# A change to a kernel

A Trainium2 kernel in Tile. Each change is traced through the code before it is run; then its result is given, and at the end why.

## The inputs

From the reference program:

~~~python
D_MODEL = 2048
BATCH = 1
SEQ = 256
DEPTH = 1
DEC_BATCH = 8
DEC_SEQ = 8
PAST_LEN = 2048
PAGE_SIZE = 128
D_MIX = 2 * D_MODEL
GATE_WIDTH = D_MIX // 2
GATE_HEADS = 16
GATE_HEAD_DIM = GATE_WIDTH // GATE_HEADS
CHUNK = 128
SSM_WIDTH = D_MIX - GATE_WIDTH
SSM_HEAD_DIM = 64
SSM_HEADS = SSM_WIDTH // SSM_HEAD_DIM
SSM_GROUPS = 4
SSM_STATE = 128
SSM_CONV = 4
SSM_CHUNK = 128
SSM_CONV_DIM = SSM_WIDTH + 2 * SSM_GROUPS * SSM_STATE
IN_DIM = 2 * GATE_WIDTH + SSM_WIDTH + SSM_CONV_DIM + SSM_HEADS
D_FF = 11 * D_MODEL // 4
FFN_CONV = 3
EPS = 1e-6
kernel_name = "hybrid_chunkmlp_ssd_convffn_step"
_drawn_inputs = setup_inputs
def setup_inputs(seed: int = 0) -> dict:
    key = jax.random.key(seed)
    ks = jax.random.split(key, 32)
    nrm = jax.random.normal
    f32 = jnp.float32
    dt0 = jnp.exp(jax.random.uniform(ks[12], (DEPTH, SSM_HEADS), f32, np.log(1e-3), np.log(1e-1)))
    return {
        "x_prompt": nrm(ks[0], (BATCH, SEQ, D_MODEL), f32),
        "x_sample": nrm(ks[1], (DEC_BATCH, DEC_SEQ, D_MODEL), f32),
        "state_ssm": 0.1 * nrm(ks[2], (DEPTH, DEC_BATCH, SSM_HEADS, SSM_HEAD_DIM, SSM_STATE), f32),
        "state_ssm_conv": nrm(ks[3], (DEPTH, DEC_BATCH, SSM_CONV - 1, SSM_CONV_DIM), f32),
        "state_ffn_conv": nrm(ks[4], (DEPTH, DEC_BATCH, FFN_CONV - 1, 2 * D_FF), f32),
        "norm_mix_pre": 1.0 + 0.1 * nrm(ks[5], (DEPTH, D_MODEL), f32),
        "w_in": nrm(ks[6], (DEPTH, D_MODEL, IN_DIM), f32) * D_MODEL ** -0.5,
        "gate_ln_g": 1.0 + 0.1 * nrm(ks[7], (DEPTH, GATE_WIDTH), f32),
        "gate_ln_b": 0.01 * nrm(ks[8], (DEPTH, GATE_WIDTH), f32),
        "gate_w_s": nrm(ks[9], (DEPTH, GATE_HEADS, CHUNK, CHUNK), f32) * CHUNK ** -0.5,
        "gate_b_s": 1.0 + 0.1 * nrm(ks[10], (DEPTH, GATE_HEADS, CHUNK), f32),
        "ssm_conv_w": nrm(ks[11], (DEPTH, SSM_CONV, SSM_CONV_DIM), f32) * SSM_CONV ** -0.5,
        "ssm_conv_b": 0.01 * nrm(ks[13], (DEPTH, SSM_CONV_DIM), f32),
        "ssm_dt_bias": dt0 + jnp.log(-jnp.expm1(-dt0)),
        "ssm_a_log": jnp.log(jax.random.uniform(ks[14], (DEPTH, SSM_HEADS), f32, 1.0, 16.0)),
        "ssm_d": 1.0 + 0.1 * nrm(ks[15], (DEPTH, SSM_HEADS), f32),
        "ssm_norm_w": 1.0 + 0.1 * nrm(ks[16], (DEPTH, SSM_WIDTH), f32),
        "w_out": nrm(ks[17], (DEPTH, D_MIX, D_MODEL), f32) * D_MIX ** -0.5,
        "norm_mix_post": 1.0 + 0.1 * nrm(ks[18], (DEPTH, D_MODEL), f32),
        "norm_ffn_pre": 1.0 + 0.1 * nrm(ks[19], (DEPTH, D_MODEL), f32),
        "ffn_w_up": nrm(ks[20], (DEPTH, D_MODEL, 2 * D_FF), f32) * D_MODEL ** -0.5,
        "ffn_conv_w": nrm(ks[21], (DEPTH, FFN_CONV, 2 * D_FF), f32) * FFN_CONV ** -0.5,
        "ffn_conv_b": 0.01 * nrm(ks[22], (DEPTH, 2 * D_FF), f32),
        "ffn_w_down": nrm(ks[23], (DEPTH, D_FF, D_MODEL), f32) * D_FF ** -0.5,
        "norm_ffn_post": 1.0 + 0.1 * nrm(ks[24], (DEPTH, D_MODEL), f32),
    }
def setup_inputs(seed=0):
    import zlib
    import numpy as np
    out = dict(_drawn_inputs(seed))
    spreads = {}
    factors = {'gate_ln_b': 5.747, 'ssm_conv_b': 3.861, 'ffn_conv_b': 6.964}
    for name, (base, spread) in spreads.items():
        noise = np.random.default_rng([zlib.crc32(name.encode()), seed]).standard_normal(out[name].shape)
        drawn = base * np.exp(spread * noise) if base else spread * noise
        out[name] = __import__('jax').numpy.asarray(drawn.astype(out[name].dtype))
    for name, factor in factors.items():
        out[name] = (out[name] * factor).astype(out[name].dtype)
    return out
~~~

## The kernel

This version passes the check below. Parts that the changes do not touch are left out, as marked.

~~~python
from contextlib import ExitStack, contextmanager, nullcontext
from itertools import repeat
import concourse.bass as bass
import concourse.tile as tile
from concourse import mybir
from concourse._compat import with_exitstack
from concourse.masks import make_block_diagonal, make_identity, make_lower_triangular, make_upper_triangular
F32 = mybir.dt.float32
F32R = mybir.dt.float32r
I32 = mybir.dt.int32
AF = mybir.ActivationFunctionType
ALU = mybir.AluOpType
PSUM = bass.MemoryType.PSUM
DRAM = bass.MemoryType.DRAM
P = 128
NP = 256
NB, TS = 8, 8
NS = NB * TS
NT = NP + NS
D = 2048
KD = D // P
DFF = 5632
NF = DFF // P
NH = 32
EPS = 1e-6
EARLY = 10
D_COL = 4 * KD + 120 + 8 * NF
# ... lines 28 to 37 left out
):
# ... lines 39 to 41 left out
    cp = ctx.enter_context(tc.tile_pool(name="cp", bufs=1))
    dr = ctx.enter_context(tc.tile_pool(name="dr", bufs=1, space=DRAM))
    wp = ctx.enter_context(tc.tile_pool(name="wp", bufs=3))
    tp = ctx.enter_context(tc.tile_pool(name="tp", bufs=2))
    mm = ctx.enter_context(tc.tile_pool(name="mm", bufs=4, space=PSUM))
    ms = ctx.enter_context(tc.tile_pool(name="ms", bufs=4, space=PSUM))
    def misc(name):
        return ms.tile([P, 512], F32, tag="ms", name=name)
    ident = cp.tile([P, P], F32, name="ident")
    with tc.high_priority(offset=200000):
        make_identity(nc, ident)
    ones = cp.tile([P, P], F32, name="ones")
    with tc.high_priority(offset=300000):
        dve.memset(ones, 1.0)
        ps = misc("early")
        for _ in range(EARLY):
            pe.matmul(ps[:, :P], ones, ones, start=True, stop=True)
    upper = cp.tile([P, P], F32, name="upper")
    later = cp.tile([P, P], F32, name="later")
    bd2 = cp.tile([P, P], F32, name="bd2")
    bsel = cp.tile([P, 4], F32, name="bsel")
    upper_s = cp.tile([P, NS], F32, name="upper_s")
    cmask = cp.tile([P, NB, 32], F32, name="cmask")
    bd = bd2[:NS, :NS]
    def masks():
        make_upper_triangular(nc, upper, 1.0, diag=True)
        make_lower_triangular(nc, later, 1.0, diag=False)
        make_block_diagonal(nc, bd2, TS)
        for r in range(4):
            rs = slice(32 * r, 32 * r + 32)
            pool.tensor_copy(bsel[rs], bd2[rs, rs].rearrange("p (b t) -> p b t", b=4)[:, :, 0])
        for r in range(2):
            rs = slice(64 * r, 64 * r + 64)
            dve.tensor_tensor(out=upper_s[rs], in0=upper[rs, rs], in1=bd2[rs, rs], op=ALU.mult)
        pool.memset(cmask, 1.0)
        cm4 = cmask.rearrange("p (h b) i -> p h b i", h=2)
# ... lines 78 to 81 left out
    prm = cp.tile([P, cols.shape[1]], F32, name="prm")
    def col(i):
        return prm[:, i:i + 1]
    def first():
        return tc.high_priority(offset=200000)
    slab_load, split_after, both, rounded = [], [None], [], []
    def slab(src, half=0, begins=False):
        n = src.shape[2]
        with tc.high_priority(offset=100000):
            m = n * src.shape[1]
            if not half:
                both[:] = [wp.tile([P, 1024], F32 if i == 0 else F32R, tag=t, name=t, bufs=3) for i, t in enumerate(("wraw", "whi", "wlo"))]
# ... lines 94 to 102 left out
        def block(k, c, width=P):
            o = k * n + c * width
            return hi[:, o:o + width], lo[:, o:o + width]
        return block
    def by_tokens(ps, x, xs, w, halves, first, last, by_part=False):
        chunks = [(x[i][:, P * c:P * c + P], wi, ps[c][g], g) for c in range(2) for g in halves for i, wi in ((0, 0), (1, 0), (0, 1))]
        both_parts = [(xs, 0, ps[2][g], g) for g in halves]
        high = [(xs[:, :NS], 1, ps[2][g][:NS], g) for g in halves]
        if by_part:
            todo = [p for i in range(2) for p in chunks[i::3]] + both_parts + chunks[2::3] + high
        else:
            todo = chunks + [p for pair in (zip(high, both_parts) if last else zip(both_parts, high)) for p in pair]
        for at, (xi, wi, out, g) in enumerate(todo):
            begins, ends = (out.shape[0] == P and not any(p[2] is out for p in ps_) for ps_ in (todo[:at], todo[at + 1:]))
            made = pe.matmul(out, xi, w[g][wi], start=first and begins, stop=last and ends)
        part_last[:] = [made.ins]
    def banks(name):
        return [[pool_.tile([P, 512], F32, tag=tag, name=name) for _ in range(2)] for pool_, tag in ((mm, "mm"), (mm, "mm"), (ms, "ms"))]
    def accumulate(ps, w, xhi, xlo, first, last):
        whi, wlo = w
        pe.matmul(ps, whi, xhi, start=first, stop=False)
        pe.matmul(ps, whi, xlo, start=False, stop=False)
        return pe.matmul(ps, wlo, xhi, start=False, stop=last).ins
    def rows_of(w, k0, nk, c0, n):
        return w[k0 * P:(k0 + nk) * P, c0:c0 + n].rearrange("(k p) n -> p k n", p=P)
    hT, part_last = [None, None], []
    bg = []
    def tick():
        while bg:
            try:
                next(bg[0])
                return
            except StopIteration:
                bg.pop(0)
    def finish(task):
        while task in bg:
            tick()
    def project(w, c0, evac, width=512, spare=False, late=None, quiet=0, ready=None, after=None, ahead=1, rate=1, more=None, held=None):
        nb = width // P
        ps = [misc(f"ps_{c0}_{j}") if spare else mm.tile([P, 512], F32, tag="mm", name=f"ps_{c0}_{j}") for j in range(nb)]
# ... lines 143 to 190 left out
    def parts_of(nb):
        return (slice(0, P), slice(P, NT)) if nb == KD - 1 else (slice(0, NT),)
    def chunk_out(w, ck, hi, lo, begins, done=None, rate=1, apart=False):
        for nb in range(KD):
            if nb % 2 == 0:
                wb = slab(rows_of(w, 4 * ck, 4, P * nb, 256))
            ps = mm.tile([P, 512], F32, tag="mm", name=f"pd_{ck}_{nb}")
            for k in range(4):
                made = accumulate(ps[:, :NT], wb(k, nb % 2), hi[:, k, :], lo[:, k, :], k == 0, k == 3)
            with first():
                if begins:
                    act.copy(acc[:, nb, :], ps[:, :NT])
                else:
                    for ts in parts_of(nb) if apart else (slice(0, NT),):
                        added_last[:] = [dve.tensor_tensor(out=acc[:, nb, ts], in0=acc[:, nb, ts], in1=ps[:, ts], op=ALU.add).ins]
            if done is not None:
                done(nb)
            if nb % 2 == 1:
                for _ in range(rate):
                    tick()
        pd_last.append(made)
    def rsqrt_of(ss, scale, n, rows=P):
        v = tp.tile([P, n], F32, tag=f"rs_v{n}", name="rs_v")[:rows]
        r = tp.tile([P, n], F32, tag=f"rs_r{n}", name="rs_r", bufs=3)[:rows]
        t = tp.tile([P, n], F32, tag=f"rs_t{n}", name="rs_t")[:rows]
# ... lines 216 to 225 left out
    def rsqrt_by_root(rest, ps, scale, rows=P):
        v = tp.tile([P, 3], F32, tag="rs_v3", name="rs_v")[:rows]
        r = tp.tile([P, 3], F32, tag="rs_r3", name="rs_r", bufs=3)[:rows]
        t = tp.tile([P, 3], F32, tag="rs_t3", name="rs_t")[:rows]
        s = tp.tile([P, 3], F32, tag="rs_s3", name="rs_s")[:rows]
# ... lines 231 to 239 left out
    def token_sums(*sqs):
        ps = misc("tsum")
        for c, o in enumerate((0, P, NT - P)):
            for i, sq in enumerate(sqs):
                ins = pe.matmul(ps[:, c:c + 1], sq[:, o:o + P], ones[:, 0:1], start=i == 0, stop=i == len(sqs) - 1).ins
        sums_ins.append(ins)
        return ps[:, 0:3]
    def spread(r, out=None):
        ps = misc("spread")
        for c, o in ((2, NT - P), (0, 0), (1, P)):
            spread_ins.append(pe.transpose(ps[:, o:o + P], r[:, c:c + 1].to_broadcast([P, P]), ident).ins)
        if out is not None:
            act.copy(out, ps[:, :NT])
        return ps[:, :NT]
    def add_square(total, x, begins, adder=pool, place=("sq", 2)):
        if begins:
            act.activation(total, x, AF.Square)
        else:
            sq = tp.tile([P, NT], F32, tag=place[0], name="sq", bufs=place[1])
            act.activation(sq, x, AF.Square)
            adder.tensor_tensor(out=total, in0=total, in1=sq, op=ALU.add)
    def squares_of(total):
        one, held = [], []
        def step(nb):
            if nb < KD - 3:
                add_square(total, acc[:, nb, :], nb == 0)
                if nb == 0:
                    act.activation(tp.tile([P, 1], F32, name="root_there", bufs=1), total[:, 0:1], AF.Sqrt)
                return
            with first():
                if nb < KD - 1:
                    held.append(misc("sq_ps")[:, :NT])
                else:
                    one.append(tp.tile([P, NT], F32, tag="sq", name="sq", bufs=2))
# ... lines 274 to 278 left out
    dacs_d = dr.tile([NH, NT + NS], F32, name="dacs_d")
    tot_d = dr.tile([NH, NB], F32, name="tot_d")
    hp = ctx.enter_context(tc.tile_pool(name="hp", bufs=1))
    hT[0] = hp.tile([P, KD, NT], F32R, tag="h_hi", name="h_hi")
    hT[1] = hp.tile([P, KD, NT], F32R, tag="h_lo", name="h_lo")
    r1 = hp.tile([P, NT], F32, name="r1")
    acc = hp.tile([P, KD, NT], F32, name="acc_mix")
    d_col = prm[:, D_COL:D_COL + 16]
    bias_bc = cp.tile([P, NH], F32, name="bias_bc")
    a_bc = cp.tile([P, NH], F32, name="a_bc")
    prm_at = dict(zip(("norm", "sc", "fw0", "fw1", "fw2", "fb"),
                      ((0, KD, 2 * KD, 3 * KD), (4 * KD, 4 * KD + 96), *((4 * KD + 120 + 2 * NF * i,) for i in range(4)))))
    sst = cp.tile([P, 24, NB, 3], F32, name="sst")
    behind_r1, func_ins = [], []
    def params():
        with tc.issue_after(slab_load[-1]):
            sp.dma_start(prm, cols)
            sp.dma_start(sst, sconv)
    def with_r1_there():
        there = tp.tile([P, 1], F32, name="r1_there")
        behind_r1.append(pool.tensor_copy(there, r1[:, 0:1]).ins)
    def scaled(ps, func, out):
        ev = tp.tile([P, NT], F32, tag="pv", name="ev", bufs=4)
        with first():
            dve.tensor_tensor(out=ev, in0=ps[:, :NT], in1=r1, op=ALU.mult)
        func_ins.append(act.activation(out, ev, func).ins)
    def split(hi, lo, x, scale=None):
        if scale is None:
            act.copy(hi, x)
            made = dve.tensor_tensor(out=lo, in0=x, in1=hi.bitcast(F32), op=ALU.subtract)
        else:
            act.activation(hi, x, AF.Copy, scale=scale)
            made = dve.scalar_tensor_tensor(out=lo, in0=x, scalar=scale, in1=hi.bitcast(F32), op0=ALU.mult, op1=ALU.subtract)
        return made.ins
    def out_parts(pool_, name):
        return (pool_.tile([P, 4, NT], F32R, tag=f"{name}hi", name=f"{name}hi"),
                pool_.tile([P, 4, NT], F32R, tag=f"{name}lo", name=f"{name}lo"))
    TOK = ((0, P), (P, P), (NP, NS))
    def by_token(ps, x, c):
        pe.transpose(ps, x[:, P * c:P * c + P], ident)
    def fourfold(out, x, i):
        act.copy(out.rearrange("p k (q t) -> p k q t", q=4), x[:, :, NP + 32 * i:NP + 32 * i + 32].unsqueeze(2).to_broadcast([P, 4, 4, 32]))
        return out
    with ExitStack() as mctx:
        op = mctx.enter_context(tc.tile_pool(name="op", bufs=1))
        bT = op.tile([P, 4, NT], F32, name="bT")
        cT = op.tile([P, 4, NT], F32, name="cT")
        pts = op.tile([P, 24, 3], F32, name="pts")
        LP = 347
        def conv_proj(c0, k0, out, *room):
            def evac(j, ps):
# ... lines 330 to 332 left out
                else:
                    pad = op.tile([P, LP], F32, tag="pad", name="pad", bufs=3)
# ... lines 335 to 342 left out
                t = op.tile([P, LP], F32, tag="cv", name="cv", bufs=2)
# ... lines 344 to 355 left out
        def heads_in(g, *room):
            xs = op.tile([P, 4, NT], F32, tag="xs", name="xs", bufs=2)
            conv_proj(X0 + 512 * g, 4 * g, lambda j: xs[:, j, :], *room)
            return xs
        dt = op.tile([P, 5, NH], F32, name="dt")
        sums = op.tile([P, 3, NH], F32, name="sums")
        dec = op.tile([P, 5, NH], F32, name="dec")
        ed = op.tile([P, 4, 4], F32, name="ed")
        tote = op.tile([P, NH, NB], F32, name="tote")
        ps_dt = []
        def dt_columns(s):
            with tc.high_priority(offset=100000):
                raw = wp.tile([P, 1024], F32, tag="wraw", name="wraw_dt", bufs=3)
                sp.dma_start(raw.rearrange("p (k n) -> p k n", n=P), rows_of(w_in, 8 * s, 8, DT0 - 96, P))
            dve.tensor_tensor(out=w_dt[:, 8 * s:8 * s + 8], in0=raw.rearrange("p (k n) -> p k n", n=P)[:, :, 96:],
                              in1=pre[:, 8 * s:8 * s + 8].unsqueeze(2).to_broadcast([P, 8, NH]), op=ALU.mult)
        def dt_products():
            ps_dt.append(misc("ps_dt"))
            for kt in range(KD):
                q = slice(32 * (kt % 4), 32 * (kt % 4) + 32)
                pe.matmul(ps_dt[0][q, :NT], w_dt[:, kt], xf[:, kt, :], start=kt < 4, stop=kt >= KD - 4, tile_position=(0, q.start))
        def steps():
            dtf = op.tile([P, NT + NS + 2 * P], F32, tag="dtf", name="dtf", bufs=1)
            dve.tensor_tensor(out=dtf[:, :NT], in0=ps_dt[0][:, :NT], in1=r1, op=ALU.mult)
            pool.tensor_copy(dtf[:, NT:NT + NS], dtf[:, NP:NT])
            for i in range(2):
                pool.tensor_copy(dtf[:, (3 + i) * P:(4 + i) * P].rearrange("p (q t) -> p q t", q=4),
                                 dtf[:, NP + 32 * i:NP + 32 * i + 32].unsqueeze(1).to_broadcast([P, 4, 32]))
            yield
            ps = misc("dt_ps")
            for c in range(5):
                pe.matmul(ps[:, NH * c:NH * c + NH], dtf[:, P * c:P * c + P], sums[:, 0], start=True, stop=True)
            H5 = 5 * NH
            dve.tensor_tensor(out=dt, in0=ps[:, :H5].rearrange("p (c h) -> p c h", c=5),
                              in1=bias_bc.unsqueeze(1).to_broadcast([P, 5, NH]), op=ALU.add)
            e = op.tile([P, 5, NH], F32, name="sp_e")
            q = dec
            z2 = tp.tile([P, NT], F32, tag="pv", name="sp_z2", bufs=4)[:, :5 * NH].rearrange("p (c h) -> p c h", c=5)
# ... lines 394 to 397 left out
            dve.tensor_tensor(out=e, in0=e, in1=q, op=ALU.mult)
            dve.tensor_tensor(out=z2, in0=e, in1=e, op=ALU.mult)
            dve.tensor_scalar(out=q, in0=z2, scalar1=2.0 / 17, scalar2=2.0 / 15, op0=ALU.mult, op1=ALU.add)
            for n in (13, 11, 9, 7, 5, 3, 1):
                dve.tensor_tensor(out=q, in0=q, in1=z2, op=ALU.mult)
                dve.tensor_scalar(out=q, in0=q, scalar1=2.0 / n, scalar2=None, op0=ALU.add)
            yield
            dve.tensor_tensor(out=q, in0=q, in1=e, op=ALU.mult)
            dve.scalar_tensor_tensor(out=dt, in0=dt, scalar=0.0, in1=q, op0=ALU.max, op1=ALU.add)
            da = e
            ea = a_bc
            act.activation(ea, a_bc, AF.Exp)
            dve.scalar_tensor_tensor(out=da, in0=dt, scalar=-1.0, in1=ea.unsqueeze(1).to_broadcast([P, 5, NH]),
                                     op0=ALU.mult, op1=ALU.mult)
            for _ in range(5):
                yield
            pool.memset(sums[:, 2], -3e38)
            ps = misc("cs_ps")
            for c in range(2):
                pe.matmul(ps[:, NH * c:NH * c + NH], upper, da[:, c], start=True, stop=True)
            for r in range(2):
                pe.matmul(ps[64 * r:64 * r + 64, 2 * NH:3 * NH], upper_s[:NS], da[:NS, 2], start=True, stop=True, tile_position=(0, 64 * r))
            dve.tensor_copy(sums[:, 0:2].rearrange("p c h -> p (c h)"), ps[:, :2 * NH])
            n4 = sums[:, 2].rearrange("p (g r i) -> p g r i", g=4, r=2)
            p4 = ps[:, 2 * NH:3 * NH].rearrange("p (g r i) -> p g r i", g=4, r=2)
            for r in range(2):
                x_at, s_at = slice(64 - 64 * r, P - 64 * r), slice(64 * r, 64 * r + 64)
                dve.tensor_copy(n4[x_at, :, r], p4[x_at, :, r])
                act.activation(ed[s_at], p4[s_at, :, r], AF.Exp)
            yield
            ps = misc("csT_ps")
            for c in range(2):
                pe.matmul(ps[:NH, P * c:P * c + P], da[:, c], upper, start=True, stop=True)
            pe.matmul(ps[:NH, NP:NT], da[:NS, 2], upper_s[:NS], start=True, stop=True)
            dacsT = op.tile([P, NT + NS + 2 * P], F32, tag="dtf", name="dacsT", bufs=1)[:, :NT + NS]
            dve.tensor_copy(dacsT[:NH, NS:], ps[:NH, :NT])
            dve.tensor_copy(dacsT[:NH, :NS], ps[:NH, NP:NT])
            sp.dma_start(dacs_d, dacsT[:NH])
            totc = op.tile([NH, NB], F32, name="totc")
            dve.tensor_copy(totc, dacsT[:NH, :NS].rearrange("p (b t) -> p b t", b=NB)[:, :, TS - 1])
            sp.dma_start(tot_d, totc)
            yield
            ps = misc("dec_ps")
            for c in range(2):
                pe.matmul(ps[:, NH * c:NH * c + NH], later, da[:, c], start=True, stop=True)
            pe.matmul(ps[:, 2 * NH:3 * NH], ones, da[:, 1], start=True, stop=True)
            later_s = tp.tile([P, NT], F32, tag="pv", name="later_s", bufs=4)[:NS, :2 * P].rearrange("p (r q t) -> p r q t", r=2, q=4)
            for r in range(2):
                rs = slice(32 * r, 32 * r + 32)
                pool.tensor_tensor(out=later_s[:, r], in0=later[:NS, rs].unsqueeze(1).to_broadcast([NS, 4, 32]),
                                   in1=bd[:, rs].unsqueeze(1).to_broadcast([NS, 4, 32]), op=ALU.mult)
                pe.matmul(ps[:, (3 + r) * NH:(4 + r) * NH], later_s[:, r].rearrange("p q t -> p (q t)"), da[:NS, 2],
                          start=True, stop=True)
            act.activation(dec.rearrange("p c h -> p (c h)"), ps[:, :H5], AF.Exp)
            dve.tensor_tensor(out=dt[:, 3:5], in0=dt[:, 3:5], in1=dec[:, 3:5], op=ALU.mult)
            sp.dma_start(tote, tot_d.unsqueeze(0).broadcast_to([P, NH, NB]))
            act.activation(tote, tote, AF.Exp)
        with tc.tile_pool(name="gp", bufs=1) as gp:
            vt = gp.tile([P, 3, D], F32, name="vt")
            flat = vt.rearrange("p c d -> p (c d)")
            pre = flat[:, :KD]
            xf = flat[:, KD:KD + KD * NT].rearrange("p (k n) -> p k n", n=NT)
            masks()
            wS = gp.tile([P, 4, NB, TS], F32, name="wS")
            pool.memset(wS[NS:], 0.0)
            held = gp.tile([P, 1], F32, name="held")
            def load_x(k, n):
                cs = slice(KD + NT * k if k else 0, KD + NT * (k + n))
                act.dma_start(flat[:, cs], xT[:, cs])
            with tc.high_priority(offset=300000):
                for k, n in ((0, 1), (1, 1), (2, 2), (4, 2)):
                    load_x(k, n)
                    if k == 1:
                        act.activation(held, ones[:, 0:1], AF.Square)
            x_split = []
            def x_ready(k0, nk):
                with tc.high_priority(offset=100000), tc.issue_after(rounded[0]) if rounded else nullcontext():
                    for kt in range(k0, k0 + nk):
                        x = xf[:, kt, :]
                        x_split.append(act.activation(hT[0][:, kt, :], x, AF.Copy, scale=pre[:, kt:kt + 1]).ins)
                        dve.scalar_tensor_tensor(out=hT[1][:, kt, :], in0=x, scalar=pre[:, kt:kt + 1],
                                                 in1=hT[0][:, kt, :].bitcast(F32), op0=ALU.mult, op1=ALU.subtract)
                        if kt % 2 == 0 and kt < 10:
                            with tc.issue_after(x_split[-1]):
                                load_x(kt + 6, 2)
                        for i in range(2):
                            dve.tensor_copy(xs_two[kt // 8][:, kt % 8, NS * i:NS * i + NS], hT[i][:, kt, NP:])
            def x_squares(kt):
                sq = acc[:, kt:kt + 2, :]
                act.activation(sq, xf[:, kt:kt + 2, :], AF.Square)
                if kt:
                    dve.tensor_tensor(out=acc[:, 0:2, :], in0=acc[:, 0:2, :], in1=sq, op=ALU.add)
            def root():
                dve.tensor_tensor(out=acc[:, 0, :], in0=acc[:, 0, :], in1=acc[:, 1, :], op=ALU.add)
                ps = misc("tsum")
                for c in range(2):
                    pe.matmul(ps[:, c:c + 1], acc[:, 0, P * c:P * c + P], ones[:, 0:1], start=True, stop=True)
                for h in range(2):
                    pe.matmul(ps[64 * h:64 * h + 64, 2:3], acc[:, 0, NP:NT], ones[:, 0:1], start=True, stop=True, tile_position=(0, 64 * h))
                return rsqrt_of(ps[:, 0:3], 1.0 / D, 3)
            w_dt = op.tile([P, 4, NT], F32, tag="xs", name="w_dt", bufs=2).rearrange("p j n -> p (j n)")[:, :KD * NH]\
                .rearrange("p (k n) -> p k n", n=NH)
            xs_two = [gp.tile([P, 4, NT], F32R, tag="vf", name="xs_two", bufs=2).rearrange("p j n -> p (j n)")[:, :8 * P]
                      .rearrange("p (k n) -> p k n", n=P) for _ in range(2)]
            for n in range(2):
                ps = banks("ps_v")
                for kt in range(KD):
# ... lines 505 to 530 left out
                    if n == 1 and kt == 4:
                        params()
                        for q in range(4):
                            rs = slice(32 * q, 32 * q + 32)
                            pool.tensor_copy(sums[rs, 0], ident[rs, rs])
                        tasks = steps()
                        next(tasks)
# ... lines 538 to 542 left out
                with first():
                    for c, g in ((0, 0), (0, 1), (1, 0), (1, 1), (2, 0), (2, 1)):
                        at, src = slice(0, NS if c == 2 else P), ps[c][g]
                        if c == 2:
                            src = acc[:, 2 + 2 * g:4 + 2 * g, :].rearrange("p k n -> p (k n)")[:NS, :512]
# ... lines 548 to 553 left out
            def layer_norm():
                mv = gp.tile([P, 3, 2], F32, name="mv")
                pool.memset(mv, 1.0)
                for c, (o, n) in enumerate(TOK):
                    st = gp.tile([P, 4, 6], F32, tag="bn", name="bn", bufs=2)
# ... lines 559 to 564 left out
                def load(q):
                    cs = slice(512 * q, 512 * q + 512)
                    for name, src in (("lg", gate_ln_g), ("lb", gate_ln_b)):
                        rows.append(gp.tile([P, 512], F32, tag=name, name=name, bufs=2))
                        with tc.issue_after(behind_r1[0]):
                            pool.dma_start(rows[-1], src[0:1, cs].broadcast_to([P, 512]))
# ... lines 571 to 583 left out
            def gate_up(g):
                uf = gp.tile([P, 4, NT], F32, tag="vf", name="uf", bufs=2)
                project(w_in, U0 + 512 * g, lambda j, ps: scaled(ps, AF.Gelu, uf[:, j, :]))
                return uf
            def gate_mix(g, uf, res):
                wT = gp.tile([P, 4, P], F32, tag="wT", name="wT", bufs=1)
                w8 = gp.tile([NS, 4, TS], F32, tag="w8", name="w8", bufs=1)
                bs = gp.tile([P, 4, P], F32, tag="bs", name="bs", bufs=1)
# ... lines 592 to 596 left out
                with tc.issue_after(rsqrt_ins[1]):
                    dve.tensor_tensor(out=wT, in0=wT, in1=upper.unsqueeze(1).to_broadcast([P, 4, P]), op=ALU.mult)
                    for j in range(4):
                        dve.tensor_tensor(out=wS[:NS, j], in0=w8[:, j].unsqueeze(1).to_broadcast([NS, NB, TS]),
                                          in1=upper_s[:NS].rearrange("p (b t) -> p b t", b=NB), op=ALU.mult)
                yield
                hi, lo = out_parts(hp, "o")
                res += hi, lo
                for j in range(4):
                    fs = slice(512 * g + P * j, 512 * g + P * j + P)
                    ps = misc("sg")
                    for c in range(2):
                        pe.matmul(ps[:, P * c:P * c + P], vt[:, c, fs], wT[:, j, :], start=True, stop=True)
                    pe.matmul(ps[:, NP:NT], vt[:, 2, fs], wS[:, j].rearrange("p b t -> p (b t)"), start=True, stop=True)
                    s = tp.tile([P, NT], F32, tag="ev", name="s", bufs=2)
                    dve.tensor_tensor(out=s[:, :NP].rearrange("p (c t) -> p c t", c=2),
                                      in0=ps[:, :NP].rearrange("p (c t) -> p c t", c=2),
                                      in1=bs[:, j, :].unsqueeze(1).to_broadcast([P, 2, P]), op=ALU.add)
                    dve.tensor_tensor(out=s[:, NP:].rearrange("p (b t) -> p b t", b=NB),
                                      in0=ps[:, NP:NT].rearrange("p (b t) -> p b t", b=NB),
                                      in1=bs[:, j, :TS].unsqueeze(1).to_broadcast([P, NB, TS]), op=ALU.add)
                    dve.tensor_tensor(out=s, in0=s, in1=uf[:, j, :], op=ALU.mult)
                    split(hi[:, j, :], lo[:, j, :], s)
# ... lines 620 to 623 left out
            rooms = [gp.tile([P, 4, NT], F32, tag="vf", name="room", bufs=2) for _ in range(2)]
# ... lines 625 to 640 left out
        with tc.tile_pool(name="sd", bufs=1) as sd:
            btok = sd.tile([P, 2, 512], F32, name="btok")
            bsp = sd.tile([P, 2, 512], F32R, name="bsp")
            shared = op.tile([P, NT + NS + 2 * P], F32, tag="dtf", name="cb_cms", bufs=1)
# ... lines 645 to 647 left out
            for c in range(4):
                ps = misc("bt_ps")
                b4 = bT if c < 2 else fourfold(sd.tile([P, 4, P], F32, tag="xde", name="b4", bufs=2), bT, c - 2)
# ... lines 651 to 654 left out
                else:
                    b = bsp[:, c - 2]
                    act.copy(b, ps)
                    for rs in (slice(32, 64), slice(96, P)):
                        dve.tensor_tensor(out=b[rs], in0=ps[rs], in1=b[rs].bitcast(F32), op=ALU.subtract)
            def by_head(ap):
                return ap.rearrange("p (h d) -> p h d", d=64)
            x_of = {0: x0}
            rest = []
            def idle_products(ps, n):
                for _ in range(n):
                    ins = pe.matmul(ps, bsp[:, 0, :P], bsp[:, 0, :], start=True, stop=True).ins
                return ins
            def ssd(g):
                xs = x_of[g]
                h0 = 8 * g
                bs = slice(P * g, P * g + P)
                def load_state(i):
                    st = [sd.tile([P, 512], F32, tag="st", name="st", bufs=6) for _ in range(2)]
                    for h in range(2):
                        sp.dma_start(st[h], state_ssm[4 * h + i, g])
                    return st
                def load_sums(j):
                    cs = sd.tile([P, 2, NT], F32, tag="cs", name="cs", bufs=3)
                    o = NS * (j // 2)
                    sp.dma_start(cs, dacs_d[h0 + 2 * j:h0 + 2 * j + 2, o:o + NT].unsqueeze(0).broadcast_to([P, 2, NT]))
                    return cs
                sts = [load_state(i) for i in range(3)]
                xdt = sd.tile([P, 3, 512], F32, tag="xdt", name="xdt", bufs=1)
                def times(out, ps, c, at=slice(0, P), h=slice(0, 8)):
                    n = h.stop - h.start
                    dve.tensor_tensor(out=by_head(out), in0=by_head(ps),
                                      in1=dt[at, c, h0 + h.start:h0 + h.stop].unsqueeze(2).to_broadcast([at.stop - at.start, n, 64]), op=ALU.mult)
                xsp = sd.tile([P, 2, 512], F32R, tag="xsp", name="xsp", bufs=1)
                def decayed(i, c):
                    xde = sd.tile([P, 512], F32, tag="xde", name="xde", bufs=2)
                    pool.tensor_tensor(out=by_head(xde), in0=by_head(xdt[:, c, :]),
                                       in1=dec[:, i, h0:h0 + 8].unsqueeze(2).to_broadcast([P, 8, 64]), op=ALU.mult)
                    return xde
                def x_of_samples(i):
                    ps = misc("xt_ps")
                    x4 = fourfold(sd.tile([P, 4, P], F32, tag="xde", name="x4", bufs=2), xs, i)
                    for j in range(4):
                        by_token(ps[:, P * j:P * j + P], x4[:, j], 0)
                    xq = sd.tile([P, 512], F32, tag="xde", name="xq", bufs=2)
                    times(xq, ps, 3 + i)
                    act.copy(xsp[:, i], xq)
                    dve.tensor_tensor(out=xsp[64:, i], in0=xq[64:], in1=xsp[64:, i].bitcast(F32), op=ALU.subtract)
                    for r in range(2):
                        at = slice(64 - 64 * r + 32 * i, 96 - 64 * r + 32 * i)
                        times(xdt[at, 2, 256 * r:256 * r + 256], ps[at, 256 * r:256 * r + 256], 2, at, slice(4 * r, 4 * r + 4))
                for c in range(2):
                    ps = misc("xt_ps")
# ... lines 708 to 713 left out
                for c in range(2):
                    pe.matmul(ps[:, P * c:P * c + P], bT[:, g, P * c:P * c + P], cT[:, g, P * c:P * c + P],
                              start=True, stop=True)
                for r in range(2):
                    pe.matmul(ps[64 * r:64 * r + 64, NP:NT], bT[:, g, NP:NT], cT[:, g, NP:NT], start=True, stop=True,
                              tile_position=(0, 64 * r))
                dve.tensor_tensor(out=cb[:, NS:NT].rearrange("p (c t) -> p c t", c=2),
                                  in0=ps[:, :NP].rearrange("p (c t) -> p c t", c=2),
                                  in1=upper.unsqueeze(1).to_broadcast([P, 2, P]), op=ALU.mult)
                dve.tensor_tensor(out=cb[NS:, :NS], in0=ps[NS:, NP:NT], in1=upper_s[NS:], op=ALU.mult)
                dve.tensor_tensor(out=cb[:NS, NT:], in0=ps[:NS, NP:NT], in1=upper_s[:NS], op=ALU.mult)
                yield
                for hb in range(2):
                    dve.tensor_tensor(out=cms[:, 4 * hb:4 * hb + 4], in0=cmask[:, 4 * hb:4 * hb + 4],
                                      in1=cT[:, g, NP + 32 * hb:NP + 32 * hb + 32].unsqueeze(1).to_broadcast([P, 4, 32]),
                                      op=ALU.mult)
                x_of_samples(0)
                yield
                ps = misc("s1_ps")
                pe.matmul(ps, btok[:, 0, bs], x0d, start=True, stop=True)
                s1 = sd.tile([P, 512], F32, tag="s1", name="s1", bufs=1)
                act.copy(s1, ps)
                ps_yo = misc("yo_ps")
                def with_c(i, st):
                    for r in range(2):
                        for h in range(2):
                            row = 64 * r + 32 * h
                            pe.matmul(ps_yo[row:row + 32, :256], cms[:, 4 * h + i, :], st[h][:, 256 * r:256 * r + 256],
                                      start=i == 0, stop=i == 3, tile_position=(0, row))
                def picked(i):
                    bm = sd.tile([P, 2, P], F32R, tag="bm", name="bm", bufs=2)
                    act.activation(bm, bsp[:, :, bs].bitcast(F32), AF.Copy, scale=bsel[:, i:i + 1])
                    return bm
                def shrunk(i, st):
                    with first():
                        for h in range(2):
                            pool.tensor_tensor(out=by_head(st[h]), in0=by_head(st[h]),
                                               in1=tote[:, h0:h0 + 8, 4 * h + i:4 * h + i + 1].to_broadcast([P, 8, 64]), op=ALU.mult)
                def grown(st, bm):
                    for h in range(2):
                        ps = misc("up_ps")
                        made = pe.matmul(ps, bm[:, h], xsp[:, h], start=True, stop=True)
                        with first():
                            dve.tensor_tensor(out=st[h], in0=st[h], in1=ps, op=ALU.add)
                    return made.ins
                def store_state(i, st, by=act):
                    for h in range(2):
                        by.dma_start(o_ssm_s[4 * h + i, g], st[h])
                def yo_to_xdt():
                    for r in range(2):
                        at = slice(64 * r, 64 * r + 64)
                        dve.tensor_tensor(out=by_head(xdt[at, 2, 256 * r:256 * r + 256]), in0=by_head(ps_yo[at, :256]),
                                          in1=ed[at, g, :].unsqueeze(2).to_broadcast([64, 4, 64]), op=ALU.mult)
                bms = {}
                def begin(i):
                    with_c(i, sts[i])
                    bms[i] = picked(i)
                    shrunk(i, sts[i])
                def end(i, by=act):
                    made = grown(sts[i], bms.pop(i))
                    store_state(i, sts[i], by)
                    return made
                for i in range(4):
                    if i < 3:
                        begin(i)
                    else:
                        sts.append(load_state(3))
                    if i:
                        end(i - 1)
                    yield
                    if i == 0:
                        x_of_samples(1)
# ... lines 786 to 789 left out
                if g < 3:
                    end(3)
                    yield
                made = {}
                def places(hl):
                    return ((NS, P), (NS + P, P), (0, NS)) if hl < 4 else ((0, P), (P, P), (NP, NS))
                def decays(hl):
                    j, i = hl // 2, hl % 2
                    at = places(hl)
                    if i == 0:
                        cs = load_sums(j)
                        cpx = sd.tile([P, 2, P], F32, tag="cpx", name="cpx", bufs=2)
                        act.activation(cpx, cs[:, :, at[1][0]:at[1][0] + P], AF.Exp)
                        pool.tensor_tensor(out=cpx, in0=cpx, in1=cT[:, g, P:2 * P].unsqueeze(1).to_broadcast([P, 2, P]),
                                           op=ALU.mult)
                    else:
                        cs, cpx = made[hl - 1][1:]
                    m = cs[:, i]
                    for c, (o, n) in enumerate(at):
# ... lines 809 to 811 left out
                    dve.tensor_tensor(out=m, in0=m, in1=cb[:, o:o + NT], op=ALU.mult)
                    made[hl] = m, cs, cpx
                def products(j):
                    ps = misc("y_ps")
                    pair = [(i, *made[2 * j + i]) for i in range(2)]
                    def both(cols, w, x, **flags):
                        for i, m, _, cpx in pair:
                            hl = 2 * j + i
                            pe.matmul(ps[64 * i:64 * i + 64, cols], w(hl), x(hl, m, cpx), tile_position=(0, 64 * i), **flags)
                    def hs(hl):
                        return slice(64 * hl, 64 * hl + 64)
                    c0, c1, sm = (slice(o, o + n) for o, n in places(2 * j))
                    both(slice(0, P), lambda hl: xdt[:, 0, hs(hl)], lambda hl, m, cpx: m[:, c0], start=True, stop=True)
                    both(slice(P, NP), lambda hl: xdt[:, 1, hs(hl)], lambda hl, m, cpx: m[:, c1], start=True, stop=False)
                    both(slice(P, NP), lambda hl: s1[:, hs(hl)], lambda hl, m, cpx: cpx[:, hl % 2, :], start=False, stop=True)
                    both(slice(NP, NT), lambda hl: xdt[:, 2, hs(hl)], lambda hl, m, cpx: m[:, sm], start=True, stop=True)
                    y = xs[:, j, :]
                    dve.scalar_tensor_tensor(out=y, in0=y, scalar=d_col[:, 4 * g + j:4 * g + j + 1], in1=ps[:, :NT],
# ... lines 830 to 839 left out
                pool.tensor_tensor(out=by_head(s1), in0=by_head(s1),
                                   in1=dec[:, 2, h0:h0 + 8].unsqueeze(2).to_broadcast([P, 8, 64]), op=ALU.mult)
                def final():
                    ps = misc("fin_ps")
                    made = pe.matmul(ps, btok[:, 1, bs], x1d, start=True, stop=True)
                    yield made.ins
                    dve.tensor_tensor(out=s1, in0=s1, in1=ps, op=ALU.add)
                    (pool if g == 3 else act).dma_start(o_ssm_p[g], s1)
                    yield
# ... lines 849 to 857 left out
            def heads_out(g, rate, later):
                ssq = hp.tile([P, NT], F32, tag="ssq", name="ssq")
                y = x_of.pop(g)
                def z_evac(j, ps):
                    if j == 0:
                        finish(tasks[g])
                    zs = tp.tile([P, NT], F32, tag="ev", name="zs", bufs=2)
                    with first():
                        scaled(ps, AF.Silu, zs)
                        dve.tensor_tensor(out=y[:, j, :], in0=y[:, j, :], in1=zs, op=ALU.mult)
                        add_square(ssq, y[:, j, :], j == 0, dve)
                project(w_in, Z0 + 512 * g, z_evac, quiet=4, rate=rate)
                def norm():
                    yield from repeat(None, later)
                    with first():
                        r = rsqrt_of(token_sums(ssq), 1.0 / 512, 3)
                    yield from repeat(None, later)
                    rb = spread(r)
                    res[g] += [h[:, KD - 4:] for h in hT] if g == 3 else out_parts(hp, "o")
                    for j in range(4):
                        dve.tensor_tensor(out=y[:, j, :], in0=y[:, j, :], in1=rb, op=ALU.mult)
                        split(res[g][0][:, j, :], res[g][1][:, j, :], y[:, j, :], col(prm_at["norm"][3] + 4 * g + j))
# ... lines 880 to 882 left out
            def heads_in_next(g):
                x_of[g] = heads_in(g)
                bg.append(tasks[g])
# ... lines 886 to 901 left out
            sq2 = hp.tile([P, NT], F32, tag="ssq", name="sq2")
            squares, one = squares_of(sq2)
            chunk_out(w_out, 7, *res[3], False, squares, apart=True)
            act.dma_start(o_sconv_p, pts)
            act.dma_start(o_sconv_s, sst)
            with first():
                with tc.issue_after(pd_last[-1]), tc.issue_after(added_last[0]):
                    made = rest[0]()
                with tc.issue_after(made):
                    most = token_sums(sq2)
                with tc.issue_after(sums_ins[-1]):
                    ps = token_sums(*one)
                with tc.issue_after(sums_ins[-1]):
                    made = next(rest[1])
                r = rsqrt_by_root(most, ps, 1.0 / D)
                behind = rsqrt_ins[-1]
                idle = misc("idle")
                with tc.issue_after(made):
                    made = idle_products(idle, 1)
                with tc.issue_after(made):
                    r2b = spread(r)
                with tc.issue_after(spread_ins[-1]):
                    idle_products(idle, 7)
            sq3 = hp.tile([P, NT], F32, tag="ssq", name="sq3")
            xr, added = {}, []
            def load_x(q):
                xr[q] = op.tile([P, 4, NT], F32, tag="xs", name="xr", bufs=2)
                sp.dma_start(xr[q], xT[:, KD + 4 * q * NT:KD + (4 * q + 4) * NT].rearrange("p (k n) -> p k n", n=NT))
            def x1_ready(k0, nk):
                for kt in range(k0, k0 + nk):
                    q, k = kt // 4, kt % 4
                    a = acc[:, kt, :]
                    with first() if kt < 2 else tc.high_priority(offset=100000):
                        with tc.issue_after(added[0]) if kt == 1 else nullcontext():
                            dve.scalar_tensor_tensor(out=a, in0=a, scalar=col(prm_at["norm"][0] + kt), in1=r2b, op0=ALU.mult, op1=ALU.mult)
                        added.append(dve.tensor_tensor(out=a, in0=a, in1=xr[q][:, k, :], op=ALU.add).ins)
                        low.append(split(hT[0][:, kt, :], hT[1][:, kt, :], a, col(prm_at["norm"][1] + kt)))
                        if k == 3 and q < 2:
                            load_x(q + 2)
# ... lines 941 to 946 left out
            room = [op.tile([P, 4, NT], F32, tag="xs", name="sq_two", bufs=2) for _ in range(2)]
# ... lines 948 to 956 left out
    with tc.tile_pool(name="fp", bufs=1) as fp:
        r3 = fp.tile([P, NT], F32, name="r3")
        LF = 338
        ptf = fp.tile([P, 2 * NF, 2], F32, name="ptf")
        def ffn_up(g):
            fst = fp.tile([P, 2, 4, NB, 2], F32, tag="fst", name="fst", bufs=2)
# ... lines 963 to 965 left out
            stg = fp.tile([P, 2, 4, NB, 2], F32, tag="stg", name="stg", bufs=2)
            gcv = fp.tile([P, 4, LF], F32, tag="gcv", name="gcv", bufs=2)
            hi = fp.tile([P, 4, NT], F32R, tag="fhi", name="fhi", bufs=2)
            lo = fp.tile([P, 4, NT], F32R, tag="flo", name="flo", bufs=2)
            def evac(half, j, ps):
                k = NF * half + 4 * g + j
                n = 336
                pad = fp.tile([P, LF], F32, tag="pad", name="pad", bufs=5)
# ... lines 974 to 982 left out
                else:
                    t = fp.tile([P, LF], F32, tag="ucv", name="ucv", bufs=2)
# ... lines 985 to 994 left out
                a = fp.tile([P, NT], F32, tag="a", name="a", bufs=2)
# ... lines 996 to 1000 left out
            if g == 0:
                ps = misc("ps_one")
                for i in range(2):
                    wb = slab(rows_of(ffn_w_up, 8 * i, 8, DFF + 256, P))
                    for k in range(8):
                        kt = 8 * i + k
                        made = accumulate(ps[:, :NT], wb(k, 0), hT[0][:, kt, :], hT[1][:, kt, :], kt == 0, kt == KD - 1)
                        if kt == 4:
                            with first(), tc.issue_after(made):
                                r = rsqrt_by_root(None, token_sums(sq3), 1.0 / D)
                with first():
# ... lines 1012 to 1015 left out
                ps = mm.tile([P, 512], F32, tag="mm", name="ps_other")
# ... lines 1017 to 1029 left out
        sq4 = fp.tile([P, NT], F32, name="sq4")
        ident_r = fp.tile([P, P], F32R, name="ident_r")
        act.copy(ident_r, ident)
        squares, one = squares_of(sq4)
        def last(nb):
            a = acc[:, nb, :]
            squares(nb)
            act.activation(a, a, AF.Copy, scale=col(prm_at["norm"][2] + nb))
        IN_PARTS = (0, 1, 2, 4, 5, 7, 8, 9, 11, 12, 13, 14)
        def x1_parts(nb):
            if nb in IN_PARTS:
                split(hT[0][:, (nb - 4) % KD, :], hT[1][:, (nb - 4) % KD, :], x1[:, nb, :])
        NG = NF // 4
        nxt = ffn_up(0)
        for g in range(NG):
# ... lines 1045 to 1047 left out
            if g == 0:
                acc = fp.tile([P, KD, NT], F32, name="acc_ffn")
            chunk_out(ffn_w_down, g, hi, lo, g == 0, last if g == NG - 1 else x1_parts if g == NG - 2 else None, apart=g == NG - 1)
        act.dma_start(o_fconv_p, ptf)
        BY_PE, BY_VECTOR, BY_POOL = (1, 5, 7, 9, 11, 12, 14), (0, 2, 4, 8, 13), (3, 6, 10, 15)
        x1p, taken = {}, {}
        @contextmanager
        def behind(eng):
            with tc.issue_after(taken[eng]) if eng in taken else nullcontext():
                yield
        def hand_over(pool_, tag, *blocks):
            for nb in blocks:
                with behind("pe"):
                    x1p[nb] = pool_.tile([P, 512], F32, tag=tag, name="x1p")[:, :NT]
                    if nb in IN_PARTS:
                        pe.matmul(x1p[nb], ident_r, hT[0][:, (nb - 4) % KD, :], start=True, stop=False)
                        made = pe.matmul(x1p[nb], ident_r, hT[1][:, (nb - 4) % KD, :], start=False, stop=nb in BY_VECTOR)
                    else:
                        made = pe.matmul(x1p[nb], ident, x1[:, nb, :], start=True, stop=nb in BY_VECTOR)
                    taken["pe"] = made.ins
        def add_in(nb):
            with behind("pe"):
                taken["pe"] = pe.matmul(x1p[nb], ident, acc[:, nb, :], start=False, stop=True).ins
            with behind("act"):
                taken["act"] = act.copy(acc[:, nb, :], x1p[nb]).ins
        def by_vector(*ops):
            for op, nb in ops:
                f = acc[:, nb, :]
                with behind("dve"):
                    taken["dve"] = dve.tensor_tensor(out=f, in0=f, in1=r4 if op == ALU.mult else x1p[nb], op=op).ins
# ... lines 1078 to 1086 left out
        with behind("pe"):
            r4 = spread(r)
            r4s = fp.tile([P, NT], F32, name="r4s")
# ... lines 1090 to 1113 left out
        for nb in (12, 14):
            add_in(nb)
        for ks in (slice(0, 1), slice(1, 2), slice(2, 3), slice(3, 4), slice(4, 6), slice(6, 8), slice(8, 10), slice(10, 12),
                   slice(12, 14), slice(15, 16)):
            with behind("sp"):
                taken["sp"] = sp.dma_start(o_y[:, ks, :], acc[:, ks, :]).ins
        with behind("act"):
            act.dma_start(o_y[:, 14, :], acc[:, 14, :])
_OUTS = [
# ... lines 1123 to 1130 left out
    def blocks(v):
        return v.reshape(-1, P).T
    def states(v, n):
        return v.reshape(v.shape[0], v.shape[1], n, P).transpose(3, 2, 0, 1)
# ... lines 1135 to 1153 left out
def returned(r):
    import numpy as np
    y = r["out_y"].transpose(2, 1, 0).reshape(NT, D)
    def rows(v):
        return np.moveaxis(v, (1, 0), (-2, -1)).reshape(*v.shape[2:], -1)
    def heads(v):
        return v.transpose(0, 1, 3, 2).reshape(1, -1, NH, 64, P)
    out = (y[:NP][None], y[NP:].reshape(NB, TS, D), heads(r["out_ssm_state_prompt"][None]),
           rows(r["out_ssm_conv_prompt"])[None, None], rows(r["out_ffn_conv_prompt"])[None, None],
           r["out_chunk_v_prompt"], heads(r["out_ssm_state_sample"]),
           rows(r["out_ssm_conv_sample"])[None], rows(r["out_ffn_conv_sample"])[None], r["out_chunk_v_sample"])
    return tuple(np.ascontiguousarray(v) for v in out)
def kernel(**inputs):
# ... lines 1167 to 1173 left out
    args = [nc.dram_tensor(name, a.shape, _mybir.dt.from_np(a.dtype), kind="ExternalInput").ap() for name, a in arrays.items()]
    for name, shape in _OUTS:
        args.append(nc.dram_tensor(f"out_{name}", shape, _mybir.dt.float32, kind="ExternalOutput").ap())
# ... lines 1177 to 1181 left out
~~~

## The check

Each version is built for the chip and then run in the instruction-level simulator with its race detector on. The run must end, and the outputs must be finite and agree with the reference within bounds. A version can fail by a data race, a semaphore race, a deadlock, NaN or inf, wrong values, a read of memory that it has not written, or a refusal by the build. The simulator fills memory that was never written with NaN and refuses most reads of bytes that still belong to an earlier tile. Tile gives a tile its slot at its first write; tiles of one tag take their slots in the order in which the code first writes them, while other ready work may be reordered; a deadlock over slots is found when the kernel is built.

## Change 1, to the kernel above

~~~diff
--- before.py
+++ after.py
@@ -752,7 +752,7 @@
                 def grown(st, bm):
                     for h in range(2):
                         ps = misc("up_ps")
-                        made = pe.matmul(ps, bm[:, h], xsp[:, h], start=True, stop=True)
+                        made = [pe.matmul(ps, bm[32 * q:32 * q + 32, h], xsp[32 * q:32 * q + 32, h], start=q == 0, stop=q == 3, tile_position=(32 * q, 0)) for q in range(4)][-1]
                         with first():
                             dve.tensor_tensor(out=st[h], in0=st[h], in1=ps, op=ALU.add)
                     return made.ins
~~~

### Trace

1. The diff has one hunk, in `grown`. One matmul with 128 contraction rows becomes four, for q = 0..3, on `bm[32q:32q+32, h]` and `xsp[32q:32q+32, h]`, with `start=q == 0`, `stop=q == 3` and `tile_position=(32 * q, 0)`. All four write the same `ps` (tag "ms", [P, 512] F32). `made` is the last of them. No pool, tag, semaphore or tile shape changes.

2. Shapes. `bm` is [P, 2, P] F32R, so `bm[32q:32q+32, h]` is 32 x 128. `xsp` is [P, 2, 512] F32R, so its slice is 32 x 512. The output is 128 x 512 F32, 2048 bytes per partition, exactly one bank. The starts 0, 32, 64 and 96 match the row positions, and the output starts at partition 0, which matches column 0. The contraction length is 32 on both sides. The printed lines show no illegal operand.

3. Names. Is everything read in the comprehension bound? `ps`, `h`, `bm` and `xsp` come from the enclosing scopes, `q` from the comprehension. `[-1]` gives the q = 3 matmul, and `made.ins` still exists. This closes on the returned expression.

4. Are the operand rows written first? `picked` writes all 128 partitions of `bm` through `act.activation(bm, bsp[:, :, bs]...)`. `x_of_samples(i)` writes `xsp[:, i]` in full with `act.copy(xsp[:, i], xq)` and then replaces rows 64 to 127. In the stage loop, i = 0 runs `begin(0)`, yields and then runs `x_of_samples(1)`; i = 1 is the first trip to call `end(0)`. Both halves of `xsp` therefore exist at the first `grown`. No unwritten bytes are read.

5. Arithmetic, if the four ran one after another. For h = 0, q = 0 clears the written-bits of the bank over all four output quadrants and overwrites; q = 1, 2 and 3 find the bits set and add. The total covers rows 0..31, 32..63, 64..95 and 96..127, the same sum as before in another order. An fp32 reordering of this kind would not move the outputs beyond a reasonable bound. Values alone raise no fault.

6. Do the four run one after another? They occupy row groups 0, 1, 2 and 3 of the array. The Trainium skill's TensorE page says that matmuls in different row groups run concurrently, starting about 4 ns apart, while 512 columns take more than 200 ns. At h = 0, the q = 1 matmul starts with q = 0 barely begun. The same holds for q = 2 and q = 3, and again on the h = 1 trip with its own `ps`.

7. Where do the concurrent tiles write? Each writes all 128 output partitions and all 512 columns of one bank. The skill's PSUM page says that different column tiles may access one bank at once, but different row tiles may not, and that software must synchronise them. It reports a collision error from four fp32 columns per matmul upward on one bank and quadrant; here there are 512 columns and all four quadrants.

8. Does any line order them? Between q = 0 and q = 1 there is no `issue_after`, no wait and no instruction of another engine. Even `issue_after` adds only an edge without a semaphore. Automatic dependencies do see the overlapping writes, but two TensorE instructions receive only queue order for a bank. That order suffices within one row tile and is not enough across row tiles. In-order completion of matmuls does not help either, since their write streams overlap in time before either completes. The question stays open against the code: nothing closes it.

9. Does the earlier code already do this somewhere? The printed tiled matmuls use `(0, q.start)`, `(0, 64 * r)`, `(0, row)`, `(0, 64 * h)` and `(0, 64 * i)`: row position 0 every time, with the column position varying. Those are column tiles on disjoint output partitions, the permitted case. The change brings in the first nonzero row position in the printed code, so the earlier pass gives this pattern no cover.

10. Neighbours. The vector add of `ps` into `st[h]` reads after the writes. The dependency tracker orders it through a semaphore, and the preceding `pe.matmul` of `with_c` writes `ps_yo`, a different bank. No slot demand is added: each h still takes one "ms" tile, so no new slot cycle arises.

11. Weighing. Shapes, initialisation, slots and the sum all hold. The fault is four row tiles writing one PSUM bank with only queue order between them, met at the first `end(0)` of the first group and certain on every schedule, because the four are issued from adjacent code without a wait. The forecast is a PSUM bank conflict reported as a data race. The remaining doubt is whether the build refuses this form for F32R first, or whether the detector accepts queue order.

Verdict before the run: it fails with a data race (chance of passing: 11 in 100).

### Result

The version failed with a data race.

~~~text
PsumBankConflict: PSUM bank conflict (core 0): PE WRITE(up_ps_4437) and the earlier PE WRITE(up_ps_4437) both use PSUM bank 7, partitions 0-31, and nothing orders them: the earlier instruction is PE instruction #2696 and engine PE is only synchronized with PE instructions through #2635. PSUM collision: two Tensor Engine matmuls from different row tiles (stationary operands at SBUF partitions 0 and 32, tiling mode 32x128) write the same PSUM bank quadrant (partitions 0-127 and 0-127) without ordering. The PE array runs different row tiles of one tiling mode concurrently; on trn2 this is NRT error 1004 (PSUM_COLLISION) at 4 or more fp32 columns per matmul and silently wrong sums at 1-2 columns.
Prior Instruction I-4438 :  PE Matmult wait:S[DVE_49]>=490 out=[dt.float32@up_ps_4437_set:[[512, 128], [1, 512]]] in=[dt.float32r@xsp_4245_set:[[1024, 32], [1, 512]], dt.float32r@bm_4352_set:[[256, 32], [1, 128]]] start_tensor_calc=True stop_tensor_calc=False tile_size=(32, 128) tile_position=(0, 0) 
Current Instruction I-4439 :  PE Matmult out=[dt.float32@up_ps_4437_set:[[512, 128], [1, 512]]] in=[dt.float32r@xsp_4245_set+32768:[[1024, 32], [1, 512]], dt.float32r@bm_4352_set+8192:[[256, 32], [1, 128]]] start_tensor_calc=False stop_tensor_calc=False tile_size=(32, 128) tile_position=(32, 0) 
~~~

## Trying a fix

Steps 6 to 8 found it: PE instruction I-4438 (row tile 0) and I-4439 (row tile 32) write bank 7 of `up_ps_4437`, unordered. The repair must separate their banks; queue order cannot. A `misc` tile per `q`, added in turn, keeps the four row tiles. No other printed place slips.

~~~diff
--- before.py
+++ after.py
@@ -752,8 +752,10 @@
                 def grown(st, bm):
                     for h in range(2):
-                        ps = misc("up_ps")
-                        made = [pe.matmul(ps, bm[32 * q:32 * q + 32, h], xsp[32 * q:32 * q + 32, h], start=q == 0, stop=q == 3, tile_position=(32 * q, 0)) for q in range(4)][-1]
-                        with first():
-                            dve.tensor_tensor(out=st[h], in0=st[h], in1=ps, op=ALU.add)
+                        for q in range(4):
+                            rs = slice(32 * q, 32 * q + 32)
+                            ps = misc("up_ps")
+                            made = pe.matmul(ps, bm[rs, h], xsp[rs, h], start=True, stop=True, tile_position=(32 * q, 0))
+                            with first():
+                                dve.tensor_tensor(out=st[h], in0=st[h], in1=ps, op=ALU.add)
                     return made.ins
                 def store_state(i, st, by=act):
~~~

Live tiles never share a bank, and a reused slot waits for the vector add that read its previous product. The sum stays the same apart from fp32 rounding. Each call of `grown` now takes eight "ms" tiles instead of two, but every tile is freed by its own add, so one free slot suffices. The main remaining risk is a slot or issue-order cycle near the `rest` calls, whose code is partly left out; it looks small. Chance of passing: 88 in 100.

The patched version passed the check.

The run confirms that separate tiles clear the conflict, that the build accepts F32R row tiles and that eight "ms" tiles per `grown` fit; the patched version was not run on a chip. It cures the fault but gives up accumulation in PSUM: four vector adds per `h` replace one. "The repair must separate their banks" is too strong: waiting on each row tile's completion semaphore before the next write would also do.

## Why change 1 failed

The deciding rule is on the Trainium skill's PSUM page: different row tiles may not write one bank at the same time, and software must synchronise them. The start and stop flags would be right only if the writes were serial. Before the change, one matmul over all 128 contraction rows was a single row tile, so no second one existed. A chip would be harmed too: the same page gives error 1004 from 4 fp32 columns per matmul.

The trace in hindsight. Steps 6 to 8 decided it and hold. Step 9 holds against the printed calls. The result settles both doubts of step 11: the build accepted the F32R tiles, and the checker did not take queue order as enough. The patched version keeps four row tiles and gives each its own PSUM tile; its pass also bears out step 5, that reordering the sum does no harm, since the four partial products are added separately there. The trace named no second fault, and none appeared.

To carry over. When matmuls of one tiling mode at different row positions of the array follow one another, as equal pieces of a matmul split along the contraction do, check whether they write the same PSUM bank and quadrant, even at different columns; queue order and correct start/stop flags do not make those writes safe.
